# A change to a kernel

A Trainium2 kernel in Tile. Each change is traced through the code before it is run; then its result is given, and at the end why.

## The inputs

From the reference program:

~~~python
D_MODEL = 2048
BATCH = 1
SEQ = 2048
DEPTH = 1
DEC_BATCH = 8
DEC_SEQ = 8
PAST_LEN = 16384
PAGE_SIZE = 128
D_MIX = D_MODEL
LRU_WIDTH = D_MIX // 2
LRU_HEADS = 8
LRU_HEAD_DIM = LRU_WIDTH // LRU_HEADS
LRU_C = 8.0
CONV_WIDTH = 4
SGU_WIDTH = D_MIX - LRU_WIDTH
SGU_HEADS = 8
SGU_HEAD_DIM = SGU_WIDTH // SGU_HEADS
CHUNK = 128
PROJ_WIDTH = 2 * LRU_WIDTH + 3 * SGU_WIDTH
EPS = 1e-6
kernel_name = "hymba_rglru_chunk_sgu_decode_step"
_drawn_inputs = setup_inputs
def setup_inputs(seed: int = 0) -> dict:
    key = jax.random.key(seed)
    ks = jax.random.split(key, 20)
    f32 = jnp.float32
    a_c = jax.random.uniform(ks[9], (DEPTH, LRU_WIDTH), f32, 0.9, 0.999)
    a = a_c ** (1.0 / LRU_C)
    lam = jnp.log(a) - jnp.log1p(-a)
    return {
        "x_prompt": jax.random.normal(ks[0], (BATCH, SEQ, D_MODEL), f32),
        "x_sample": jax.random.normal(ks[1], (DEC_BATCH, DEC_SEQ, D_MODEL), f32),
        "state_rglru_conv": jax.random.normal(ks[2], (DEPTH, DEC_BATCH, CONV_WIDTH - 1, LRU_WIDTH), f32),
        "state_rglru_h": 0.5 * jax.random.normal(ks[3], (DEPTH, DEC_BATCH, LRU_WIDTH), f32),
        "pre_norm_g": 1.0 + 0.02 * jax.random.normal(ks[4], (DEPTH, D_MODEL), f32),
        "post_norm_g": 1.0 + 0.02 * jax.random.normal(ks[5], (DEPTH, D_MODEL), f32),
        "w_in": jax.random.normal(ks[6], (DEPTH, D_MODEL, PROJ_WIDTH), f32) * D_MODEL ** -0.5,
        "conv_w": jax.random.normal(ks[7], (DEPTH, CONV_WIDTH, LRU_WIDTH), f32) * CONV_WIDTH ** -0.5,
        "conv_b": 0.01 * jax.random.normal(ks[8], (DEPTH, LRU_WIDTH), f32),
        "w_rgate": jax.random.normal(ks[10], (DEPTH, LRU_HEADS, LRU_HEAD_DIM, LRU_HEAD_DIM), f32) * LRU_HEAD_DIM ** -0.5,
        "b_rgate": 0.01 * jax.random.normal(ks[11], (DEPTH, LRU_HEADS, LRU_HEAD_DIM), f32),
        "w_igate": jax.random.normal(ks[12], (DEPTH, LRU_HEADS, LRU_HEAD_DIM, LRU_HEAD_DIM), f32) * LRU_HEAD_DIM ** -0.5,
        "b_igate": 0.01 * jax.random.normal(ks[13], (DEPTH, LRU_HEADS, LRU_HEAD_DIM), f32),
        "lru_lambda": lam,
        "sgu_norm_g": 1.0 + 0.02 * jax.random.normal(ks[14], (DEPTH, SGU_WIDTH), f32),
        "w_spatial": jax.random.normal(ks[15], (DEPTH, SGU_HEADS, CHUNK, CHUNK), f32) * CHUNK ** -0.5,
        "b_spatial": 1.0 + 0.02 * jax.random.normal(ks[16], (DEPTH, SGU_HEADS, CHUNK), f32),
        "w_out": jax.random.normal(ks[17], (DEPTH, D_MIX, D_MODEL), f32) * D_MIX ** -0.5,
    }
def setup_inputs(seed=0):
    import zlib
    import numpy as np
    out = dict(_drawn_inputs(seed))
    spreads = {}
    factors = {'post_norm_g': 10.944,
     'b_rgate': 22.653,
     'b_igate': 8.0,
     'sgu_norm_g': 8.181,
     'b_spatial': 14.913}
    for name, (base, spread) in spreads.items():
        noise = np.random.default_rng([zlib.crc32(name.encode()), seed]).standard_normal(out[name].shape)
        drawn = base * np.exp(spread * noise) if base else spread * noise
        out[name] = __import__('jax').numpy.asarray(drawn.astype(out[name].dtype))
    for name, factor in factors.items():
        out[name] = (out[name] * factor).astype(out[name].dtype)
    return out
~~~

## The kernel

This version passes the check below. Parts that the changes do not touch are left out, as marked.

~~~python
from collections import defaultdict
from contextlib import ExitStack
import concourse.bass as bass
import concourse.tile as tile
from concourse import mybir
from concourse.masks import make_identity
from concourse._compat import with_exitstack
F32 = mybir.dt.float32
F32R = mybir.dt.float32r
AF = mybir.ActivationFunctionType
ALU = mybir.AluOpType
AX = mybir.AxisListType
P = 128
D = 2048
KT = D // P
NH = 8
EPS = 1e-6
PROMPT = 2048
NS = 8
LS = 8
SAMP = NS * LS
TP = 512
TH = TP // 2
NG = PROMPT // TP
# ... lines 25 to 27 left out
HALF = KT // 2
Q = 512
W = 1024
DW = 516
CUTS = [slice(0, 256), slice(256, 512), slice(512, 1024)]
HOIST = 50
SPREAD = (2, 5, 8, 11)
LOOK = 3
# ... lines 36 to 43 stand in the diff
    PSUM = bass.MemoryType.PSUM
    cp = ctx.enter_context(tc.tile_pool(name="cp", bufs=1))
    wp = ctx.enter_context(tc.tile_pool(name="wp", bufs=3))
    mp = ctx.enter_context(tc.tile_pool(name="mp", bufs=2))
    dp = ctx.enter_context(tc.tile_pool(name="dp", bufs=13))
    hp = ctx.enter_context(tc.tile_pool(name="hp", bufs=1, space=bass.MemoryType.DRAM))
    ps_g = ctx.enter_context(tc.tile_pool(name="ps_g", bufs=6, space=PSUM))
    ps_a = ctx.enter_context(tc.tile_pool(name="ps_a", bufs=2, space=PSUM))
    first = ExitStack()
    zp = first.enter_context(tc.tile_pool(name="zp", bufs=KT))
    gp = first.enter_context(tc.tile_pool(name="gp", bufs=1))
    bp = first.enter_context(tc.tile_pool(name="bp", bufs=14))
    def blk(name, dt=F32):
        return bp.tile([P, T0 + 3], dt, tag="blk", name=name)
    def dbl(name, dt=F32):
        return dp.tile([P, 2, DW], dt, tag="dbl", name=name)
# ... lines 60 to 72 left out
    side = nc.gpsimd
    def load_consts():
# ... lines 75 to 86 left out
        later(nc.gpsimd.dma_start(bsb, bass.AP(tensor=b.tensor, offset=b.offset, ap=[[0, P], [P, NH], [1, P]])))
# ... lines 88 to 92 left out
    def decay_rate():
        lam = cv[:, C_LAM:C_LAM + NH]
        t = [gp.tile([P, NH], F32, name=f"lm{i}") for i in range(5)]
        later(nc.vector.tensor_scalar(t[0], lam, -1.0, 0.0, op0=ALU.mult, op1=ALU.max))
        later(nc.scalar.activation(t[1], lam, AF.Abs))
        nc.scalar.activation(t[1], t[1], AF.Exp, scale=-1.0)
        nc.vector.tensor_scalar(t[2], t[1], 2.0, None, op0=ALU.add)
# ... lines 100 to 102 left out
        nc.vector.tensor_scalar(t[4], t[3], 1.0 / 21.0, None, op0=ALU.mult)
        for n in range(19, 1, -2):
            nc.vector.scalar_tensor_tensor(t[4], t[4], 1.0 / n, t[3], op0=ALU.add, op1=ALU.mult)
        nc.vector.scalar_tensor_tensor(t[4], t[4], 1.0, t[2], op0=ALU.add, op1=ALU.mult)
        nc.vector.scalar_tensor_tensor(t[4], t[4], 2.0, t[0], op0=ALU.mult, op1=ALU.add)
        pos = cp.tile([P, NH], F32, name="rate_p")
        neg = cp.tile([P, NH], F32, name="rate_n")
        nc.vector.tensor_scalar(pos, t[4], 8.0, None, op0=ALU.mult)
        nc.vector.tensor_scalar(neg, t[4], -8.0, None, op0=ALU.mult)
# ... lines 112 to 116 left out
    state = {}
    def rsqrt_small(ss, n, out, name):
        w = ss.shape[-1]
        s = mp.tile([P, 2, 8], F32, tag="rsm", name=f"rsm{name}")
        m, q = s[:ss.shape[0], 0, :w], s[:ss.shape[0], 1, :w]
        nc.vector.tensor_scalar(m, ss, 1.0 / n, EPS, op0=ALU.mult, op1=ALU.add)
# ... lines 123 to 126 left out
        nc.vector.tensor_scalar(q, q, -0.5, 1.5, op0=ALU.mult, op1=ALU.add)
        nc.vector.tensor_mul(out, out, q)
    def split(src, hi, lo, scale=None):
        if scale is None:
            nc.scalar.activation(hi, src, AF.Copy)
            nc.vector.tensor_sub(lo, src, hi.bitcast(F32))
        else:
            nc.scalar.activation(hi, src, AF.Copy, scale=scale)
            nc.vector.scalar_tensor_tensor(lo, src, scale, hi.bitcast(F32), op0=ALU.mult, op1=ALU.subtract)
    queue = []
    done = {"load": 0, "hi": 0, "lo": 0}
    def cuts_of(n):
        return CUTS if n < 2 else [slice(0, W)]
    def load_one(n):
        key, src = queue[n]
        src = src()
        raw = wp.tile([P, W], F32, tag="wraw", name="wraw" + "_".join(str(x) for x in key))
        for sl in cuts_of(n):
            nc.sync.dma_start(raw[:, sl], src[:, sl])
        state["raw", key] = raw
    def hi_one(n):
        key = queue[n][0]
        raw = state["raw", key]
        h = wp.tile([P, W], F32R, tag="wh", name="wh" + "_".join(str(x) for x in key))
        for sl in cuts_of(n):
            nc.scalar.activation(h[:, sl], raw[:, sl], AF.Copy)
        state["wh", key] = h
    def lo_one(n):
        key = queue[n][0]
        raw, h = state.pop(("raw", key)), state.pop(("wh", key))
        l = wp.tile([P, W], F32R, tag="wl", name="wl" + "_".join(str(x) for x in key))
        for sl in cuts_of(n):
            nc.vector.tensor_sub(l[:, sl], raw[:, sl], h[:, sl].bitcast(F32))
# ... lines 160 to 177 left out
    def quadrants(unit):
        kind, j, u = unit
        if kind == "c":
            return {"B11": cm_src("w_in", j, 0), "B21": cm_src("w_in", j, 1),
                    "B12": cm_src("w_in", j + 1, 0), "B22": cm_src("w_in", j + 1, 1)}
        return {"B11": tm_src(kind, 2 * j, u), "B21": tm_src(kind, 2 * j, 4 + u),
                "B12": tm_src(kind, 2 * j + 1, u), "B22": tm_src(kind, 2 * j + 1, 4 + u)}
    sums = {}
    def make_sums(unit):
# ... lines 187 to 189 left out
        for b in ("B11", "B12", "B22", "B21"):
            t[b] = flat(dbl(f"p{b}{nm}"), W)
            side.dma_start(t[b], src[b])
        def put(k, x):
            sums[unit, k] = hp.tile([P, W], F32, name=f"{k}_{nm}")
            side.dma_start(sums[unit, k], x)
        nc.vector.tensor_add(t["B11"], t["B11"], t["B12"])
        put("P1", t["B11"])
        nc.vector.tensor_add(t["B12"], t["B12"], t["B22"])
        put("P3", t["B12"])
        nc.vector.tensor_add(t["B22"], t["B22"], t["B11"])
        put("P2", t["B22"])
        nc.vector.tensor_add(t["B21"], t["B21"], t["B22"])
        put("P4", t["B21"])
# ... lines 204 to 207 left out
    def row_rstd(acc, name):
        st = mp.tile([P, 5], F32, tag="rsS", name=f"rsS{name}")
        rt = mp.tile([P, 5], F32, tag="rsT", name=f"rsT{name}")
        rb = (mp if name[0] == "o" else gp).tile([P, T0], F32, tag=f"rsB{name}", name=f"rsB{name}", bufs=1)
# ... lines 212 to 216 left out
        with tc.high_priority(offset=HOIST):
# ... lines 218 to 220 left out
        with tc.high_priority(offset=HOIST):
            nc.vector.memset(st[:, 4:5], 0.0)
        with tc.high_priority(offset=HOIST):
            nc.vector.tensor_mul(dg[:SAMP, TP:T0], p2[:SAMP, :SAMP], ident[:SAMP, :SAMP])
        with tc.high_priority(offset=HOIST):
            nc.vector.reduce_sum(st[:, :4], d4, axis=AX.X)
        with tc.high_priority(offset=HOIST):
            nc.vector.reduce_sum(st[:SAMP, 4:5], dg[:SAMP, TP:T0], axis=AX.X)
        with tc.high_priority(offset=HOIST):
# ... lines 230 to 235 left out
        with tc.high_priority(offset=HOIST):
# ... lines 237 to 239 left out
        with tc.high_priority(offset=HOIST):
            nc.vector.tensor_copy(rb[:, :TP], p)
        with tc.high_priority(offset=HOIST):
# ... lines 243 to 245 left out
        with tc.high_priority(offset=HOIST):
# ... lines 247 to 250 left out
    def add_squares(key, k, src, name, dve=False):
# ... lines 252 to 283 left out
    def is_v(job):
        return job[0] == "v"
# ... lines 286 to 294 left out
        job, i = piece
# ... lines 296 to 303 left out
        job, i = piece
# ... lines 305 to 334 left out
    def on_xr(job):
        _, h = job
        xr = blk(f"xr0_{h}")
# ... lines 338 to 351 left out
    def gate_weights(g, hp_):
# ... lines 353 to 356 left out
    def gate_weights_split(g, hp_):
# ... lines 358 to 388 left out
        state[kind, h] = s
    def lru0(hs):
        t = T0
        R, I, A, C, X = {}, {}, {}, {}, {}
# ... lines 393 to 405 left out
        for h in hs:
# ... lines 407 to 411 left out
            tmp = mp.tile([P, NS], F32, tag="ah", name=f"ah{h}")
# ... lines 413 to 422 left out
            nc.vector.tensor_mul(X[h], X[h], state.pop(("gr", h))[:, :t])
# ... lines 424 to 426 left out
    def on_v0(job):
        _, b = job
# ... lines 429 to 432 left out
        for c, p in enumerate(banks(job)):
# ... lines 434 to 437 left out
            nc.scalar.activation(v[:n, :Q], p[:n], AF.Gelu_apprx_tanh, scale=state["rxT"][:n, c:c + 1])
            state["vn", c, b] = v
        for c in range(NC0):
            n = min(P, T0 - c * P)
            s = blk(f"vq0_{c}_{b}")
            nc.scalar.activation(s[:n, :Q], state["vn", c, b][:n, :Q], AF.Square, accum_out=ss[:n, c, b:b + 1])
    def norm_v0():
        ss = state["vss"]
        sv = mp.tile([P, 5], F32, tag="vsv", name="vsv0")
        rv = mp.tile([P, 5], F32, tag="vrv", name="vrv0")
        nc.vector.tensor_add(sv, ss[:, :, 0], ss[:, :, 1])
        rsqrt_small(sv, NH * P, rv, "v0")
        for c in range(NC0):
            n = min(P, T0 - c * P)
            for b in range(2):
                v = state["vn", c, b]
                nc.vector.tensor_scalar(v[:n, :Q], v[:n, :Q], rv[:n, c:c + 1], None, op0=ALU.mult)
        gs = a["sgu_g"]
        for b in range(2):
            gb = blk(f"gb{b}")[:SAMP, :Q]
            nc.gpsimd.dma_start(gb, bass.AP(tensor=gs.tensor, offset=gs.offset + b * Q, ap=[[0, SAMP], [1, Q]]))
            nc.vector.tensor_mul(gb, gb, state["vn", 4, b][:SAMP, :Q])
            nc.gpsimd.dma_start(a["o_v"][:, b * Q:(b + 1) * Q], gb)
    def on_u0(job):
        _, j = job
# ... lines 463 to 465 left out
        nc.scalar.activation(u[:, :T0], u[:, :T0], AF.Gelu_apprx_tanh)
        nc.gpsimd.tensor_mul(u[:, :T0], u[:, :T0], state.pop(("gs", h))[:, :T0])
# ... lines 468 to 475 left out
    def spatial_dve(h, p, s):
        b = bsb[:, h:h + 1, :].to_broadcast([P, TP // P, P])
        nc.vector.scalar_tensor_tensor(s.rearrange("p (c t) -> p c t", t=P),
                                       p.rearrange("p (c t) -> p c t", t=P), col(C_SG, h), b,
                                       op0=ALU.mult, op1=ALU.add)
    def spatial0(h):
# ... lines 482 to 489 left out
        nc.vector.scalar_tensor_tensor(s[:, TP:t].rearrange("p (s l) -> p s l", s=NS),
                                       p2[:, :SAMP].rearrange("p (s l) -> p s l", s=NS),
                                       col(C_SG, h), b2, op0=ALU.mult, op1=ALU.add)
        u = state.pop(("u", h))
        nc.vector.tensor_mul(u[:, :t], u[:, :t], s[:, :t])
        if h < 6:
            sp = hp.tile([P, T0], F32, name=f"cat0_{NH + h}")
            side.dma_start(sp, u[:, :t])
# ... lines 498 to 500 left out
    def on_out0(job):
        _, j = job
        o = blk(f"o0_{j}") if j < 11 else flat(dbl(f"o0_{j}"), T0)
        for p, of, n in cm_banks(job):
# ... lines 505 to 507 left out
        side.dma_start(sp, o[:, :T0])
        state["o0", j] = sp
    def finish0_load(j):
        o = state["fin", j] = flat(dbl(f"fo0_{j}"), T0)
        side.dma_start(o, state.pop(("o0", j)))
    def finish0_scale(j):
        o = state["fin", j]
        nc.vector.scalar_tensor_tensor(o, o, col(C_POST, j), state["roB"], op0=ALU.mult, op1=ALU.mult)
    def finish0_add(j):
        side.dma_start(state["fin", j], a["x0"][j], accum_op=ALU.add)
    def finish0_store(j):
        side.dma_start(a["y0"][j], state.pop(("fin", j)))
    def stat_load(g, n):
        c, b = divmod(n, 2)
        x = flat(dbl(f"xs{g}_{c}_{b}"), W)
        side.dma_start(x, a[f"xt{g}"][c * P:(c + 1) * P, b * W:(b + 1) * W])
        state["xs", g, n] = x
    def stat_sum(g, n):
        c, b = divmod(n, 2)
        if n == 0:
            state["xss", g] = mp.tile([P, 4, 2], F32, tag="xss", name=f"xss{g}")
        x = state.pop(("xs", g, n))
        nc.scalar.activation(x, x, AF.Square, accum_out=state["xss", g][:, c, b:b + 1])
    def stat_rstd(g):
        sv = mp.tile([P, 4], F32, tag="xsv", name=f"xsv{g}")
        rt = mp.tile([P, 4], F32, tag="xrt", name=f"xrt{g}")
        nc.vector.reduce_sum(sv, state["xss", g], axis=AX.X)
        rsqrt_small(sv, D, rt, f"x{g}")
        state["xd", g] = d = dbl(f"xd{g}")
# ... lines 537 to 545 left out
    def z_raw(g, j):
        x = dbl(f"xr{g}_{j}")
        side.dma_start(x[:, :, :TP], a[f"x{g}"][2 * j:2 * j + 2].rearrange("k p t -> p k t"))
        state["R", g, j] = x
    def z_norm(g, j, rows=(0, 1)):
        x = state["R", g, j]
        for i in rows:
            nc.vector.scalar_tensor_tensor(x[:, i, :TP], x[:, i, :TP], col(C_PRE, 2 * j + i), state["rB", g],
                                           op0=ALU.mult, op1=ALU.mult)
    def parts(key, j):
        lo, hi = state[(*key, j)], state.get((*key, 4 + j))
        q = {"A11": lo[:, :, :TH], "A21": lo[:, :, TH:TP]}
        if hi is not None:
            q["A12"], q["A22"] = hi[:, :, :TH], hi[:, :, TH:TP]
        return q
    PLACE = {"A11": "A11", "A22": "A22", "E": "A22", "A12": "A12", "D3": "A21", "D1": "A11", "F": "A12"}
    def pre(key, c, j):
        q = parts(key, j)
        if c == "D3":
            nc.vector.tensor_sub(q["A21"], q["A11"], q["A21"])
        elif c == "E":
            nc.vector.tensor_add(q["A22"], q["A21"], q["A22"])
        elif c == "D1":
            nc.vector.tensor_sub(q["A11"], q["A11"], q["A22"])
        elif c == "F":
            nc.vector.tensor_sub(q["A12"], q["A12"], q["A22"])
    def z_hi(key, c, j):
        nm = "".join(str(x) for x in key)
        t = (zhi if c in ("A11", "A22") else zlo).tile([P, 2, 2, TH], F32R, tag=f"z{c}", name=f"{nm}{c}_{j}")
        nc.scalar.activation(t[:, 0], parts(key, j)[PLACE[c]], AF.Copy)
# ... lines 576 to 579 left out
    def mm_quad(unit_pair, r, p, bk):
        h, l = state["w", unit_pair]
        out = bk[:, p * TH:(p + 1) * TH]
        cont = PROD[r] in ("B21", "B22")
        for kk in range(HALF):
            t = state["Z", ACTS[r], kk // 2]
            zh, zl = t[:, 0, kk % 2], t[:, 1, kk % 2]
            wh, wl = h[:, kk * P:(kk + 1) * P], l[:, kk * P:(kk + 1) * P]
            for n_pass, (w, zz) in enumerate(((wh, zh), (wh, zl), (wl, zh))):
                nc.tensor.matmul(out, w, zz, start=(not cont and p == 0 and kk == 0 and n_pass == 0),
                                 stop=(kk == HALF - 1 and n_pass == 2), skip_group_check=True)
    def mm_wide(key, r, u, bks):
        h, l = state["w", key]
        cont = PROD[r] in ("B21", "B22")
        for kl in range(2):
            kk = 2 * u + kl
            t = state["Z", ACTS[r], kk // 2]
            wh, wl = h[:, kl * Q:(kl + 1) * Q], l[:, kl * Q:(kl + 1) * Q]
            for b in range(2):
                zh, zl = (t[:, i, kk % 2, b * P:(b + 1) * P] for i in range(2))
                for n_pass, (zz, w) in enumerate(((zh, wh), (zh, wl), (zl, wh))):
                    nc.tensor.matmul(bks[b], zz, w, start=(not cont and kk == 0 and n_pass == 0),
                                     stop=(kk == HALF - 1 and n_pass == 2), skip_group_check=True)
    BANK = {"B11": "a", "P4": "e", "P2": "b", "B21": "a", "P3": "c", "P1": "d", "B22": "d"}
    def evac(r, bk, tmp, put):
# ... lines 605 to 619 stand in the diff
    early, tasks, late = defaultdict(list), defaultdict(list), defaultdict(list)
    def at2(s, f, *args):
        tasks[s].append((f, *args))
    def quad(g, name, unit_pairs, put):
        bks, tmp = {}, {}
        def mm(r, p, key):
            b = BANK[PROD[r]]
            if p == 0 and b not in bks:
                bks[b] = bank(f"q{g}{name}{b}")
            mm_quad(key, r, p, bks[b])
# ... lines 630 to 636 stand in the diff
                key = (g, *u, k)
                steps2.append((mm, r, p, key))
            early[len(steps2)].append((take_product, r))
    def wide(g, name, kind, q, put):
        bks, tmp = {}, {}
        def mm(r, u, key):
            b = BANK[PROD[r]]
            if u == 0 and b not in bks:
                bks[b] = [bank(f"w{g}{name}{b}{i}") for i in range(2)]
            mm_wide(key, r, u, bks[b])
# ... lines 647 to 656 stand in the diff
            for i in range(2):
                early[len(steps2) + (i if k != "P1" else 0)].append((take_product, r, i))
    def take(dst, ps, other, op, func=None):
        if op is None:
            nc.scalar.activation(dst, ps, func or AF.Copy)
            return
# ... lines 663 to 679 stand in the diff
            state["xc", g, hp_] = dbl(f"xc{g}_{hp_}")
        xr, xc = state["xr", g, hp_][:, i], state["xc", g, hp_][:, i]
        nc.scalar.activation(xc[:, :TP], xr[:, :TP], AF.Identity, bias=col(C_CB, hp_ + i), scale=col(C_CW, hp_ + i))
    def conv_tap(g, hp_, i, k):
        xr, xc = state["xr", g, hp_][:, i], state["xc", g, hp_][:, i]
        nc.vector.scalar_tensor_tensor(xc[:, :TP], xr[:, k:k + TP], col(C_CW + 8 * k, hp_ + i), xc[:, :TP],
                                       op0=ALU.mult, op1=ALU.add)
        if i == 1 and k == 3:
            nc.vector.tensor_copy(ccar[:, hp_:hp_ + 2, :], state.pop(("xr", g, hp_))[:, :, TP:TP + 3])
# ... lines 689 to 691 left out
    def gate_hi(g, hp_):
        xh = dbl(f"xch{g}_{hp_}", F32R)
        nc.scalar.activation(xh[:, :, :TP], state["xc", g, hp_][:, :, :TP], AF.Copy)
        state["xh", g, hp_] = xh
    def gate_lo(g, hp_):
        xl = dbl(f"xcl{g}_{hp_}", F32R)
# ... lines 698 to 700 left out
    def gate_mm(g, hp_, w):
        xh, xl = state["xh", g, hp_], state["xl", g, hp_]
        ws = slice(w * P, (w + 1) * P)
        for i in range(2):
            w2h, w2l = state["gw", hp_ + i]
            state["gp", i] = p = aux(f"g{w}_{g}_{hp_ + i}")
            for n_pass, (ww, xx) in enumerate(((w2h, xh), (w2h, xl), (w2l, xh))):
                nc.tensor.matmul(p, ww[:, ws], xx[:, i, :TP], start=n_pass == 0, stop=n_pass == 2)
    def gate_sig(g, hp_, w):
        nm, b = (("r", C_BR), ("i", C_BI))[w]
        t = state[nm, g, hp_] = dbl(f"{nm}{g}_{hp_}")
        for i in range(2):
            nc.scalar.activation(t[:, i, :TP], state.pop(("gp", i)), AF.Sigmoid, bias=col(b, hp_ + i))
    def lru_tanh(g, hp_):
        R, t = state["r", g, hp_], dbl(f"t{g}_{hp_}")
# ... lines 716 to 722 left out
    def lru_sq(g, hp_):
        q = state["q", g, hp_] = dbl(f"q{g}_{hp_}")
        nc.scalar.activation(q[:, :, :TP], state["r", g, hp_][:, :, :TP], AF.Square)
    def lru_mult(g, hp_):
        t = state["t", g, hp_][:, :, :TP]
        nc.vector.scalar_tensor_tensor(t, state.pop(("q", g, hp_))[:, :, :TP], 1.0, t, op0=ALU.add, op1=ALU.mult)
    def mul(dst, src):
        d = state[dst][:, :, :TP]
        nc.vector.tensor_mul(d, d, state[src][:, :, :TP])
    def lru_scan(g, hp_, i):
        h = hp_ + i
        X = state["xc", g, hp_]
        nc.vector.tensor_tensor_scan(X[:, i, :TP], state["r", g, hp_][:, i, :TP], state["i", g, hp_][:, i, :TP],
                                     hcar[:, h:h + 1], op0=ALU.mult, op1=ALU.add)
        nc.vector.tensor_copy(hcar[:, h:h + 1], X[:, i, TP - 1:TP])
    def lru_end(g, hp_):
        mul(("xc", g, hp_), ("gr", g, hp_))
# ... lines 740 to 746 stand in the diff
                if (half, 0) not in fresh:
# ... lines 748 to 757 stand in the diff
        return put
    def norm_v(g):
        sv = mp.tile([P, 4], F32, tag="vsv", name=f"vsv{g}")
        rv = state["rv", g] = mp.tile([P, 4], F32, tag="vrv", name=f"vrv{g}")
        nc.vector.reduce_sum(sv, state["vss", g], axis=AX.X)
        rsqrt_small(sv, NH * P, rv, f"v{g}")
    def scale_v(g, b):
        for c in range(4):
# ... lines 766 to 779 stand in the diff
    def spatial_take(g, hp_, i):
        if i == 0:
            state["s", g, hp_] = dbl(f"s{g}_{hp_}")
        spatial_dve(hp_ + i, state["sp"], state["s", g, hp_][:, i, :TP])
    def end_u(g, hp_):
        mul(("u", g, hp_), ("gs", g, hp_))
# ... lines 786 to 792 stand in the diff
                if half not in fresh:
# ... lines 794 to 807 stand in the diff
                state["osp", g, half, qq] = sp
        return put
    def out_rstd(g):
        sv = mp.tile([P, 4], F32, tag="osv", name=f"osv{g}")
# ... lines 812 to 834 stand in the diff
    def finish_store(g, half, qq):
        side.dma_start(rows("y", g, half, qq), state.pop(("fin", g, half, qq))[:, :, :Q])
    def last_finish(g, c, qq):
# ... lines 838 to 844 stand in the diff
    for hp_ in range(0, NH, 2):
        jobs += [("xr", hp_), ("xr", hp_ + 1), ("gr", NH + hp_), ("gr", NH + hp_ + 1)]
    jobs += [("v", 0), ("v", 1)]
    for h in range(0, NH, 2):
        jobs += [("gs", 4 * NH + h), ("gs", 4 * NH + h + 1), ("u", 2 * NH + h), ("u", 2 * NH + h + 1)]
    jobs += [("out", j) for j in range(KT)]
    steps = []
    for job in jobs:
        kind, j = job
        pcs = [(job, i) for i in range(KT // 2 if is_v(job) else 2)]
        if job == ("xr", 0):
            other = ("xr", 1)
            steps += [[pcs[0], (other, 0)], [pcs[1]], [(other, 1)]]
        elif job == ("xr", 1):
            continue
        else:
            steps += [[p] for p in pcs]
    for s in steps:
        for job, i in s:
            kind, j = job
            if is_v(job):
# ... lines 866 to 868 left out
            queue.append(((0, *job, i), src))
    XG = [[("c", h, 0), ("c", NH + h, 0)] for h in range(0, NH, 2)]
    UG = [[("c", 2 * NH + h, 0), ("c", 4 * NH + h, 0)] for h in range(0, NH, 2)]
    for g in range(1, NG):
        def add_quad(us):
            for k in PROD:
                for u in us:
                    queue.append(((g, *u, k), prod_src(u, k)))
        def add_wide(kind, q):
            for k in PROD:
                for u in range(4):
                    queue.append(((g, kind, q, u, k), prod_src((kind, q, u), k)))
# ... lines 881 to 887 left out
    pos_of = {key: n for n, (key, _) in enumerate(queue)}
    handlers = {"xr": on_xr, "gr": on_silu, "gs": on_silu, "v": on_v0, "u": on_u0, "out": on_out0}
    mid = {}
    plan = {job: [(handlers[job[0]], job)] for job in jobs}
    def at(job, f, *args):
        plan[job].append((f, *args))
    f0, f1, f2 = jobs[:3]
    plan[f0], plan[f1] = [], []
    plan[f2] = [(norm_a, "x")]
    mid[jobs[3]] = [(norm_b, "x")] + [(handlers[f[0]], f) for f in (f0, f1, f2)] + [(gate_in0, 0), (gate_in0, 1)]
    for hp_ in range(0, NH, 2):
        i = jobs.index(("gr", NH + hp_ + 1))
        if hp_ == 0:
            i += 1
        else:
            at(jobs[i - 1], gate_in0, hp_)
            at(jobs[i - 1], gate_in0, hp_ + 1)
        plan[jobs[i]] = [(gate_mm0, hp_), (gate_mm0, hp_ + 1)] + plan[jobs[i]]
        at(jobs[i + 1], lru0, (hp_, hp_ + 1))
    at(("v", 1), norm_v0)
    for h in range(NH - 2):
        at(("gs", 4 * NH + h + 2), spatial0, h)
# ... lines 910 to 922 stand in the diff
    z_load(0)
    make_identity(nc, ident)
    nc.vector.memset(ones, 1.0)
    warm = cp.tile([P, 1], F32, name="warm")
    nc.scalar.activation(warm, ones[:, :1], AF.Copy)
    prep_to(1)
    for k in range(KT):
        for n in (1, 2) if k == 0 else range(k + 2, min(k + 3, KT)):
            z_load(n)
        z_do(k)
        for n, kk in ((2, 0), (3, 5), (4, 9)):
            if k == kk:
# ... lines 935 to 941 stand in the diff
        for job, i in step:
            if i == 0:
                for f, *args in mid.get(job, []):
                    f(*args)
            if i == (KT // 2 - 1 if is_v(job) else 1):
                for f, *args in plan[job]:
                    f(*args)
    nc.gpsimd.dma_start(a["o_cs"], ncs)
    nc.gpsimd.dma_start(a["o_hs"], nhs)
    first.close()
    zlo = ctx.enter_context(tc.tile_pool(name="zlo", bufs=4, reuse_waits="tile"))
    zhi = ctx.enter_context(tc.tile_pool(name="zhi", bufs=4, reuse_waits="tile"))
    for c in ACTS:
        for j in range(4):
            if c == "E":
                pre(("R", 1), "D3", j)
            if c in ("E", "D1", "F"):
                pre(("R", 1), c, j)
            z_hi(("R", 1), c, j)
            z_lo(("R", 1), c, j)
    def combine(key, c, j, s):
        at2(s, z_hi, key, c, j)
        at2(s + 1, z_lo, key, c, j)
    for g in range(1, NG):
        G = len(steps2)
        V, U, O, R2 = G + 56, G + 84, G + 140, G + 168
# ... lines 968 to 975 stand in the diff
                at2(e + 1 + m // 2, conv_tap, *k, m // 3, 1 + m % 3)
            at2(e + 4, gate_hi, *k)
            at2(e + 5, gate_lo, *k)
            at2(e + 6, act, ("gr", *k), AF.Silu)
            late[e + 6].append((gate_mm, *k, 0))
            at2(e + 7, gate_sig, *k, 0)
            late[e + 8].append((gate_mm, *k, 1))
# ... lines 983 to 985 left out
            for t, (f, *args) in zip(ts, ((mul, ("i", *k), ("xc", *k)), (lru_exp, *k), (lru_sq, *k), (lru_mult, *k),
                                          (act, ("t", *k), AF.Sqrt), (mul, ("i", *k), ("t", *k)),
                                          (lru_scan, *k, 0), (lru_scan, *k, 1), (lru_end, *k))):
                at2(e + t, f, *args)
        wide(g, "v", "w_v", 0, put_v(g))
        if g == 1:
            for j in range(KT):
                t = 4 + 3 * j // 2 if j < 10 else V + 11 + 2 * (j - 10)
                at2(t, finish0_load, j)
                t = max(t + 3, 9)
                at2(t, finish0_scale, j)
# ... lines 997 to 1008 stand in the diff
        for n, us in enumerate(UG):
            quad(g, f"ug{n}", us, put_ug(g, 2 * n))
            e, k = len(steps2), (g, 2 * n)
            for i in range(2):
                late[e - 10 + 2 * i].append((spatial_prod, *k, i))
                at2(e - 9 + 2 * i, spatial_take, *k, i)
            at2(e + 1, act, ("u", *k), AF.Gelu_apprx_tanh)
            at2(e + 2, mul, ("u", *k), ("s", *k))
            at2(e + 3, act, ("gs", *k), AF.Silu)
            at2(e + 4, end_u, *k)
# ... lines 1019 to 1040 stand in the diff
        if g + 1 < NG:
            for n in range(8):
                at2(O + 2 + 3 * n // 2, stat_load, g + 1, n)
                at2(O + 5 + 3 * n // 2, stat_sum, g + 1, n)
            at2(O + 18, stat_rstd, g + 1)
            late[O + 19].append((stat_spread, g + 1))
            at2(O + 20, stat_take, g + 1)
            for j in range(8):
                at2(O + 18 + j, z_raw, g + 1, j)
                for i in range(2):
                    at2(O + 22 + 2 * j + i, z_norm, g + 1, j, (i,))
            key = ("R", g + 1)
            for j in range(4):
# ... lines 1054 to 1067 stand in the diff
    with tc.manual_schedule():
        for s in range(len(steps2) + 4):
            upto("load", base + s + LOADS)
            upto("hi", base + s + LOOK)
            for f, *args in early[s] + tasks[s]:
                f(*args)
            upto("lo", base + s + LOOK)
            if s < len(steps2):
                f, *args = steps2[s]
                f(*args)
            for f, *args in late[s]:
# ... lines 1079 to 1085 stand in the diff
    nc.gpsimd.dma_start(a["o_hp"], hcar)
def _layout(inp):
    import numpy as np
    f = {k: np.asarray(v) for k, v in inp.items()}
    xs = f["x_sample"].reshape(SAMP, D)
    xpr = f["x_prompt"][0]
    ins = {}
    for g in range(NG):
# ... lines 1094 to 1104 left out
    def wrow(w):
        n = w.shape[1] // Q
        return np.ascontiguousarray(w.reshape(KT // 2, 2, P, n, Q).transpose(3, 0, 2, 1, 4))
# ... lines 1108 to 1124 left out
def kernel(**inputs):
# ... lines 1126 to 1133 left out
    outs = {f"y{g}": (TP, D) if g else (KT, P, T0) for g in range(NG)}
    outs.update(o_cp=(P, NH, 3), o_hp=(P, NH), o_cs=(P, NH, NS, 3), o_hs=(P, NH, NS), o_v=(SAMP, NH * P))
# ... lines 1136 to 1140 left out
    y0 = r["y0"].reshape(D, T0).T
    yp = np.concatenate([y0[:TP]] + [r[f"y{g}"] for g in range(1, NG)], axis=0)[None]
    ysm = y0[TP:].reshape(NS, LS, D)
# ... lines 1144 to 1149 left out
~~~

## The check

Each version is built for the chip and then run in the instruction-level simulator with its race detector on. The run must end, and the outputs must be finite and agree with the reference within bounds. A version can fail by a data race, a semaphore race, a deadlock, NaN or inf, wrong values, a read of memory that it has not written, or a refusal by the build. The simulator fills memory that was never written with NaN and refuses most reads of bytes that still belong to an earlier tile. Tile gives a tile its slot at its first write; tiles of one tag take their slots in the order in which the code first writes them, while other ready work may be reordered; a deadlock over slots is found when the kernel is built.

## Change 1, to the kernel above

~~~diff
--- before.py
+++ after.py
@@ -36,8 +36,8 @@
 LOADS = 6
 C_PRE, C_POST, C_CW, C_CB, C_BR, C_BI, C_LAM, C_SG = 0, 16, 32, 64, 72, 80, 88, 96
 C_N = 104
-PROD = ["B11", "P4", "P2", "B21", "P3", "P1", "B22"]
-ACTS = ["A11", "A22", "E", "A12", "D3", "D1", "F"]
+PROD = ["B11", "P4", "B21", "P2", "P1", "P3", "B22"]
+ACTS = ["A11", "A22", "A12", "E", "D1", "D3", "F"]
 @with_exitstack
 def hybrid_layer(ctx: ExitStack, tc: tile.TileContext, a):
     nc = tc.nc
@@ -605,15 +605,16 @@
         k = PROD[r]
         if k == "B11":
             nc.scalar.activation(tmp["U"], bk["a"], AF.Copy)
+        elif k == "B21":
+            put(0, 0, bk["a"], None, None)
         elif k == "P2":
             nc.vector.tensor_sub(tmp["U"], bk["b"], tmp["U"])
-        elif k == "B21":
-            put(0, 0, bk["a"], None, None)
+        elif k == "P1":
+            nc.scalar.activation(tmp["D"], bk["d"], AF.Copy)
         elif k == "P3":
-            nc.vector.tensor_sub(tmp["W"], tmp["U"], bk["c"])
-            put(0, 1, bk["e"], tmp["W"], ALU.subtract)
-        elif k == "P1":
-            put(1, 1, bk["d"], tmp["W"], ALU.add)
+            w = put(0, 1, tmp["U"], bk["c"], ALU.subtract, False)
+            put(1, 1, w, tmp["D"], ALU.add)
+            put(0, 1, bk["e"], w, ALU.subtract)
         elif k == "B22":
             put(1, 0, bk["d"], tmp["U"], ALU.add)
     steps2 = []
@@ -630,7 +631,7 @@
         def take_product(r):
             if r == 0:
                 t = dbl(f"uw{g}{name}")
-                tmp.update(U=t[:, 0, :TP], W=t[:, 1, :TP])
+                tmp.update(U=t[:, 0, :TP], D=t[:, 1, :TP])
             evac(r, bks, tmp, put)
         for r, k in enumerate(PROD):
             for p, u in enumerate(unit_pairs):
@@ -647,10 +648,10 @@
         def take_product(r, i):
             if i == 0 and r == 0:
                 tmp["U"] = dbl(f"U{g}{name}")
-            elif i == 0 and PROD[r] == "P3":
-                tmp["W"] = dbl(f"W{g}{name}")
+            elif i == 0 and PROD[r] == "P1":
+                tmp["D"] = dbl(f"D{g}{name}")
             evac(r, {x: y[i] for x, y in bks.items()}, {x: y[:, i, :TP] for x, y in tmp.items()},
-                 lambda n, half, ps, other, op: put(n, half, i, ps, other, op, tmp))
+                 lambda n, half, *args: put(n, half, i, tmp, *args))
         for r, k in enumerate(PROD):
             for u in range(4):
                 steps2.append((mm, r, u, (g, kind, q, u, k)))
@@ -663,17 +664,21 @@
         nc.vector.tensor_tensor(dst, ps, other, op=op)
         if func is not None:
             nc.scalar.activation(dst, dst, func)
+    def two(x):
+        return x if isinstance(x, list) or x is None else [x[:, :TH], x[:, TH:]]
+    def take_two(dst, ps, other, op):
+        for i in range(2):
+            take(dst[i], two(ps)[i], None if other is None else two(other)[i], op)
+        return dst
     def put_xg(g, hp_):
-        def put(n, half, ps, other, op):
+        def put(n, half, ps, other, op, last=True):
             if n == 0 and half == 0:
                 xr = state["xr", g, hp_] = dbl(f"xr{g}_{hp_}")
                 state["gr", g, hp_] = dbl(f"gr{g}_{hp_}")
                 nc.vector.tensor_copy(xr[:, :, :3], ccar[:, hp_:hp_ + 2, :])
             xr, gr = state["xr", g, hp_], state["gr", g, hp_]
             sl = slice(half * TH, (half + 1) * TH)
-            o = (lambda i: None) if other is None else (lambda i: other[:, i * TH:(i + 1) * TH])
-            take(xr[:, n, 3 + half * TH:3 + (half + 1) * TH], ps[:, :TH], o(0), op)
-            take(gr[:, n, sl], ps[:, TH:], o(1), op)
+            return take_two([xr[:, n, 3 + half * TH:3 + (half + 1) * TH], gr[:, n, sl]], ps, other, op)
         return put
     def conv_first(g, hp_, i):
         if i == 0:
@@ -740,7 +745,7 @@
         state["C", g, hp_ // 2] = state["xc", g, hp_]
     def put_v(g):
         fresh = {}
-        def put(n, half, i, ps, other, op, tmp):
+        def put(n, half, i, tmp, ps, other, op, last=True):
             if ("vss", g) not in state:
                 state["vss", g] = mp.tile([P, 4, 2], F32, tag="vss", name=f"vss{g}")
             if n == 0:
@@ -748,10 +753,12 @@
                     fresh[half, 0] = dbl(f"vn{g}_{half}")
                 t = fresh[half, 0]
             else:
-                t = tmp["U" if half == 0 else "W"]
+                t = tmp["U" if half == 0 else "D"]
             c = 2 * half + i
             v = t[:, i, :Q]
-            take(v, ps, other, op, AF.Gelu_apprx_tanh)
+            take(v, ps, other, op, AF.Gelu_apprx_tanh if last else None)
+            if not last:
+                return v
             state["vn", c, n] = v
             s = mp.tile([P, Q], F32, tag="junk", name=f"vq{g}_{c}_{n}", bufs=1)
             nc.scalar.activation(s, v, AF.Square, accum_out=state["vss", g][:, c, n:n + 1])
@@ -766,14 +773,12 @@
             v = state["vn", c, b]
             nc.vector.tensor_scalar(v, v, state["rv", g][:, c:c + 1], None, op0=ALU.mult)
     def put_ug(g, hp_):
-        def put(n, half, ps, other, op):
+        def put(n, half, ps, other, op, last=True):
             if n == 0 and half == 0:
                 state["u", g, hp_], state["gs", g, hp_] = dbl(f"u{g}_{hp_}"), dbl(f"gs{g}_{hp_}")
             u, gs = state["u", g, hp_], state["gs", g, hp_]
             sl = slice(half * TH, (half + 1) * TH)
-            o = (lambda i: None) if other is None else (lambda i: other[:, i * TH:(i + 1) * TH])
-            take(u[:, n, sl], ps[:, :TH], o(0), op)
-            take(gs[:, n, sl], ps[:, TH:], o(1), op)
+            return take_two([u[:, n, sl], gs[:, n, sl]], ps, other, op)
         return put
     def spatial_prod(g, hp_, i):
         state["sp"] = spatial_pe(hp_ + i, str(g))
@@ -786,7 +791,7 @@
         state["C", g, 4 + hp_ // 2] = state["u", g, hp_]
     def put_o(g, q):
         fresh = {}
-        def put(n, half, i, ps, other, op, tmp):
+        def put(n, half, i, tmp, ps, other, op, last=True):
             if ("oss", g) not in state:
                 state["oss", g] = mp.tile([P, 4, 4], F32, tag="oss", name=f"oss{g}")
             if n == 0:
@@ -794,14 +799,18 @@
                     fresh[half] = dbl(f"o{g}_{q}_{half}")
                 t = fresh[half]
             else:
-                t = tmp["U" if half == 0 else "W"]
+                t = tmp["U" if half == 0 else "D"]
             c, qq = 2 * half + i, 2 * q + n
             o = t[:, i, :Q]
             take(o, ps, other, op)
+            if not last:
+                return o
             s = mp.tile([P, Q], F32, tag="junk", name=f"oq{g}_{c}_{qq}", bufs=1)
             nc.scalar.activation(s, o, AF.Square, accum_out=state["oss", g][:, c, qq:qq + 1])
             if g == NG - 1:
                 state["o", g, c, qq] = o
+            elif q == 1:
+                state["fin", g, half, qq] = t
             elif i == 1:
                 sp = hp.tile([P, 2, Q], F32, name=f"o{g}_{qq}_{half}")
                 side.dma_start(sp, t[:, :, :Q])
@@ -812,23 +821,23 @@
         state["ors", g] = mp.tile([P, 4], F32, tag="ors", name=f"ors{g}")
         nc.vector.reduce_sum(sv, state["oss", g], axis=AX.X)
         rsqrt_small(sv, D, state["ors", g], f"o{g}")
-    def load_gq(g, qq):
-        gq = mp.tile([P, Q], F32, tag="gq", name=f"gq{g}_{qq}", bufs=1)
+    def load_gq(g, q):
+        gq = state["gq", q] = dbl(f"gq{g}_{q}")
         pg = a["post_g"]
-        side.dma_start(gq, bass.AP(tensor=pg.tensor, offset=pg.offset + qq * Q, ap=[[0, P], [1, Q]]))
-        state["gq"] = gq
+        nc.sync.dma_start(gq[:, :, :Q], bass.AP(tensor=pg.tensor, offset=pg.offset + 2 * q * Q,
+                                                ap=[[0, P], [Q, 2], [1, Q]]))
+    def gq(qq):
+        return state["gq", qq // 2][:, qq % 2, :Q]
     def rows(name, g, half, qq):
         return a[f"{name}{g}"][half * TH:(half + 1) * TH, qq * Q:(qq + 1) * Q].rearrange("(b p) c -> p b c", p=P)
     def finish_load(g, half, qq):
-        if half == 0:
-            load_gq(g, qq)
         o = state["fin", g, half, qq] = dbl(f"fo{g}_{half}_{qq}")
         side.dma_start(o[:, :, :Q], state.pop(("osp", g, half, qq)))
     def finish_scale(g, half, qq):
         o = state["fin", g, half, qq]
         for i in range(2):
             c = 2 * half + i
-            nc.vector.scalar_tensor_tensor(o[:, i, :Q], o[:, i, :Q], state["ors", g][:, c:c + 1], state["gq"],
+            nc.vector.scalar_tensor_tensor(o[:, i, :Q], o[:, i, :Q], state["ors", g][:, c:c + 1], gq(qq),
                                            op0=ALU.mult, op1=ALU.mult)
     def finish_add(g, half, qq):
         side.dma_start(state["fin", g, half, qq][:, :, :Q], rows("xt", g, half, qq), accum_op=ALU.add)
@@ -838,7 +847,7 @@
         o = state["o", g, c, qq]
         x = dbl(f"lx{g}_{c}_{qq}")[:, 0, :Q]
         nc.sync.dma_start(x, a[f"xt{g}"][c * P:(c + 1) * P, qq * Q:(qq + 1) * Q])
-        nc.vector.scalar_tensor_tensor(o, o, state["ors", g][:, c:c + 1], state["gq"], op0=ALU.mult, op1=ALU.mult)
+        nc.vector.scalar_tensor_tensor(o, o, state["ors", g][:, c:c + 1], gq(qq), op0=ALU.mult, op1=ALU.mult)
         nc.vector.tensor_add(x, x, o)
         nc.sync.dma_start(a[f"y{g}"][c * P:(c + 1) * P, qq * Q:(qq + 1) * Q], x)
     jobs = []
@@ -910,13 +919,19 @@
     end = ("u", 3 * NH - 1)
     plan[end] = ([(cz_do, range(8))] + plan[end]
                  + [(spatial0, NH - 2), (cz_do, range(8, 14)), (spatial0, NH - 1), (cz_do, range(14, 16))])
+    by_step = defaultdict(list)
+    clock, when = 0.0, []
+    for s in steps:
+        when.append(clock)
+        clock += sum(6.8 if is_v(job) else 6.3 for job, _ in s)
     for n, u in enumerate(units):
-        at(jobs[5 + (4 * n) // 3], make_sums, u)
+        t = 60 + 20.5 * n
+        by_step[next(i for i, x in enumerate(when) if x >= t)].append((make_sums, u))
     for n in range(8):
         at(("out", 8 + n // 4), stat_load, 1, n)
-        at(("out", 8 + n // 4), stat_sum, 1, n)
+        at(("out", 9 + n // 4), stat_sum, 1, n)
     for f in (stat_rstd, stat_spread, stat_take):
-        at(("out", 10), f, 1)
+        at(("out", 11), f, 1)
     for j in range(8):
         at(("out", 10 + j // 2), z_raw, 1, j)
         at(("out", 12 + j // 3), z_norm, 1, j)
@@ -935,7 +950,9 @@
                 prep_to(n)
     pos, neg = decay_rate()
     wst, wss, bsb, st_c, st_h = load_consts()
-    for step in steps:
+    for n, step in enumerate(steps):
+        for f, *args in by_step[n]:
+            f(*args)
         job, i = step[0]
         prep_to(pos_of[(0, *job, i)] + LOOK)
         gemm(step)
@@ -968,8 +985,8 @@
         for n, us in enumerate(XG):
             quad(g, f"xg{n}", us, put_xg(g, 2 * n))
             e, k = len(steps2), (g, 2 * n)
-            at2(e - 10, gate_weights, *k)
-            at2(e - 5, gate_weights_split, *k)
+            at2(e - 8, gate_weights, *k)
+            at2(e - 3, gate_weights_split, *k)
             at2(e, conv_first, *k, 0)
             at2(e + 1, conv_first, *k, 1)
             for m in range(6):
@@ -997,12 +1014,19 @@
                 at2(t + 1, finish0_add, j)
                 at2(t + 4, finish0_store, j)
         else:
-            for n in range(8):
-                t, k = G + 3 + 3 * n // 2, (g - 1, n % 2, n // 2)
-                at2(t, finish_load, *k)
-                at2(t + 3, finish_scale, *k)
-                at2(t + 4, finish_add, *k)
-                at2(t + 7, finish_store, *k)
+            at2(G - 1, load_gq, g - 1, 1)
+            for n in range(4):
+                k = (g - 1, (1, 1, 0, 0)[n], (3, 2, 2, 3)[n])
+                at2(G + 4 + n, finish_scale, *k)
+                at2(G + 5 + n, finish_add, *k)
+                at2(G + 10 + n, finish_store, *k)
+            at2(G + 8, load_gq, g - 1, 0)
+            for n in range(4):
+                k = (g - 1, n % 2, n // 2)
+                at2(G + 5 + n, finish_load, *k)
+                at2(G + 11 + n, finish_scale, *k)
+                at2(G + 12 + n, finish_add, *k)
+                at2(G + 17 + n, finish_store, *k)
         at2(U + 2, norm_v, g)
         at2(U + 3, scale_v, g, 0)
         at2(U + 5, scale_v, g, 1)
@@ -1019,22 +1043,17 @@
         B, key = O - 14, ("C", g)
         for j in range(4):
             combine(key, "A11", j, B + 3 + j)
-        for j, s in enumerate((B + 7, B + 7, B + 8, O + 5)):
-            combine(key, "A22", j, s)
-        for j, s in enumerate((B + 9, B + 11, B + 13, O + 2)):
-            at2(s - 1, pre, key, "D3", j)
-        for j, s in enumerate((B + 9, B + 11, B + 13, O + 6)):
+            combine(key, "A22", j, (B + 7, B + 7, B + 8, O + 5)[j])
+            at2((B + 8, B + 10, B + 12, O + 2)[j], pre, key, "D3", j)
+            combine(key, "A12", j, (B + 9, B + 11, B + 12, O + 6)[j])
+            s = (B + 10, B + 13, O + 1, O + 7)[j]
             at2(s, pre, key, "E", j)
             combine(key, "E", j, s + 1)
-        for j, s in enumerate((O + 1, O + 3, O + 5, O + 7)):
-            combine(key, "A12", j, s)
-        for j, s in enumerate((O + 7, O + 8, O + 8, O + 9)):
-            combine(key, "D3", j, s)
-        for j in range(4):
-            at2(O + 9 + j, pre, key, "D1", j)
-            combine(key, "D1", j, O + 10 + j)
-            at2(O + 13 + j, pre, key, "F", j)
-            combine(key, "F", j, O + 14 + j)
+            at2(O + 8 + j, pre, key, "D1", j)
+            combine(key, "D1", j, O + 9 + j)
+            combine(key, "D3", j, O + 13 + j)
+            at2(O + 17 + j, pre, key, "F", j)
+            combine(key, "F", j, O + 18 + j)
         for q in range(2):
             wide(g, f"o{q}", "w_or", q, put_o(g, q))
         at2(len(steps2) + 2, out_rstd, g)
@@ -1054,14 +1073,16 @@
                 combine(key, "A11", j, R2 + 2 + j)
                 combine(key, "A22", j, R2 + 8 + j)
                 at2(R2 + 10 + j, pre, key, "D3", j)
-                at2(R2 + 12 + j, pre, key, "E", j)
-                combine(key, "E", j, R2 + 13 + j)
-                combine(key, "A12", j, R2 + 16 + j)
+                combine(key, "A12", j, R2 + 12 + j)
+                at2(R2 + 14 + j, pre, key, "E", j)
+                combine(key, "E", j, R2 + 16 + j)
                 at2(R2 + 18 + j, pre, key, "D1", j)
-                combine(key, "D3", j, R2 + 19 + j)
-                combine(key, "D1", j, R2 + 22 + j)
-                at2(R2 + 22 + j, pre, key, "F", j)
+                combine(key, "D1", j, R2 + 19 + j)
+                combine(key, "D3", j, R2 + 23 + j)
+                at2(R2 + 21 + j, pre, key, "F", j)
                 combine(key, "F", j, R2 + 26 + j)
+    for q in range(2):
+        at2(len(steps2) - 3 + 2 * q, load_gq, NG - 1, q)
     late[4].append((norm_a, "o"))
     late[7].append((norm_b, "o"))
     base = pos_of[steps2[0][3]]
@@ -1079,7 +1100,6 @@
                 f(*args)
     g = NG - 1
     for qq in (0, 1, 2, 3):
-        load_gq(g, qq)
         for c in range(4):
             last_finish(g, c, qq)
     nc.gpsimd.dma_start(a["o_cp"], ccar)
~~~

### Trace

1. Hunks in order.
- `PROD`/`ACTS`: product order becomes B11, P4, B21, P2, P1, P3, B22, with matching acts. Touches the weight queue and the `ps_g` bank order.
- `evac`: P1 is copied to `tmp["D"]`; P3 does three `put` calls, the first with `last=False`.
- `quad`/`wide`: `W` becomes `D`; the `put` arguments are reordered.
- `two`, `take_two`, `put_xg`, `put_ug`: accept lists and return destinations.
- `put_v`, `put_o`: return early when not `last`; `put_o` keeps the `q == 1` tiles in `state["fin", ...]`.
- `load_gq`: moves from `mp` to tag `dbl`, on the sync queue, both quarters in one tile.
- `finish_scale`, `last_finish`: use `gq(qq)`; `finish_load` no longer calls `load_gq`.
- `by_step`: new placement of `make_sums`; the stat steps from `stat_sum` on shift by one job.
- Gate weights move to `e - 8` and `e - 3`; the finish tables, z tables and final `load_gq` calls are rewritten.

2. Arithmetic. Before: U = b−U, W = U−c, results e−W, d+W, and (d+B22)+U. Now `w = put(0, 1, tmp["U"], bk["c"], ALU.subtract, False)` is U−c in the destination of (0,1). Then `put(1, 1, w, tmp["D"], ALU.add)` gives W plus the P1 copy, and `put(0, 1, bk["e"], w, ALU.subtract)` gives e−W in place. The results are the same. Each vector operation has at most one PSUM input (c or e), and w with D are both SBUF tiles starting at partition 0. That satisfies the Trainium skill's PSUM page, which allows a VectorE instruction one PSUM tensor input.

3. Signatures. In a quad, w is a list of two APs and `two` passes it through; `None` is guarded in `take_two`. In a wide, the lambda supplies `i` and the outer `tmp`, so `put(n, half, i, tmp, ps, other, op, last)` binds correctly. For (1,1), `tmp["D"][:, i, :Q]` is both destination and `other`, which is elementwise in place. In `put_v`, `last=False` passes no Gelu, so w stays raw. `xr` and `gr` are created by (0,0) at B21, before P3 writes them.

4. Accumulation. Does B22 still add on P1? Both use bank d. `cont` suppresses `start` for B21 and B22, and P3 between them uses c, another bank. B11 is copied to U before B21 touches a: in a wide, B11 runs at steps 0–3, its copies at 4 and 5, B21 at 8. P1 is copied at step 20, B22 starts at 24. VectorE and ScalarE accesses leave the written bits alone, as the PSUM page states, so the sums continue.

5. PSUM slots, wide, six buffers. a0,a1 are written at 0; e0,e1 at 4; b0,b1 at 12, filling six. d at 16 needs two: a was read at 12 and 13. c at 20 needs two: b was read at 16 and 17, while e stays until the P3 evacuation at 24 and 25. If slots were a strict ring, c would wait for e and e for c. But allocation is from a free pool, and the passing code already keeps `("C", g, j)` tiles in `dbl` across many later first writes, which a 13-slot ring could not do. So c takes b's slots. The next wide's a at 28 finds c and e free.

6. Z tiles for C, B = O−14. The last quad reads act r at B+2r and B+2r+1. Rewrites: A11 from B+3 (last read B+1), A22 from B+7 (B+3), A12 from B+9 (B+5), E from B+11 (B+7), D1 from O+9, D3 from O+13, F from O+18 (B+13). Consumption is at O+4r+j. For j=3: A22 low O+6 against O+7; A12 low O+7 against O+11; E low O+9 against O+15; D1 low O+13 against O+19; D3 low O+17 against O+23; F low O+22 against O+27. Every write is emitted before its read.

7. In-place sources. `C` 7 is finished by `end_u` at O+4; A22 is taken at O+5. E's overwrite of A22 at O+7 follows A22's low part at O+6 and D3 at O+2. D1 overwrites A11 at O+8, after A11's low parts. F overwrites A12 from O+17 and needs only E. For R, the writes at R2+2, 8, 12, 16, 19, 23, 26 (+j) follow reads at R2+0, 4, 8, 12, 16, 20, 24 (+j). The last F part, R2+30 = G'+2, precedes its use at G'+12. The initial loop over `ACTS` also runs E before D1 and F, and D1 only after A11.

8. `dbl` slots around O. At O+12: C 8, U, the half-0 tile and two stat tiles give 12; `stat_sum` 5 is registered before `stat_load` 7. At O+25: R 8, U, D and the half-1 tile give 11, plus possibly one for `rB`, whose allocation is left out. At R2+24: R 8, U, D and two halves give 12. At G'−1, `load_gq` meets hi 4, lo at most 1, and four kept tiles, so 10. These fit 13.

9. `dbl` at the next G'. At G'+8: kept 4, loaded 4, `gq` 1 (the earlier one ended at G'+7), uw, xr, gr give 12. `gate_weights` at e−8 = G'+6 adds whatever it takes; with one tile the total is 13. `gate_weights_split` at G'+11 follows the store at G'+10. The bodies of both are left out, so this remains a tight point; nothing printed exceeds 13, and the moves from e−10 and e−5 delay their demand.

10. Finish data. (1,3) is D, (1,2) and (0,2) the fresh tiles, (0,3) is U, complete at G'+1. `out_rstd` runs at G'+2 and the first scale at G'+4. `gq` q=1 is loaded at G'−1; q=0 at G'+8 before G'+11. Quarters 0 and 1 still have `osp`. The `gq` AP is [P,2,Q] on both sides. At the end eight o tiles and two `gq` leave three slots for `lx`; `len(steps2)-1` lies inside the loop.

11. Stage 0. Step time totals about 714. The former index 5+4n/3 fits 28 units, so the last t is 613.5, which lands at out 8 with a step found. That is before stat and z loads take slots, and all sums precede the stage-two loads that need them. `stat_sum` 0–3 runs before `stat_load` 4–7 at out 9. `stat_take` at out 11 precedes `z_norm` at out 12.

12. Weighing. No value, ordering or operand fault follows from printed lines. The riskiest new access is P3's bank c while e is still live, closed by b's evacuation at steps 16 and 17 with free-pool slots. The residual risk is a build deadlock over `dbl` near G'+8 to G'+11, resting on unseen gate-weight lines. A pass is forecast.

Verdict before the run: it passes the check (chance of passing: 71 in 100).

### Result

The version passed the check. It also gave the right result on a Trainium2 chip.

## Why change 1 passed

A near version deadlocked:

~~~text
DeadlockException: Deadlock detected!
Tile gs3_0_22579 (needed by I-22581, InstActivation from kernel.py::662) is waiting for a slot of tag 'dbl' of pool 'dp' (bufs=13); all of that tag's slots are held by D3v_22192, U3v_21836, gq2_0_20036, gq2_1_19721, s3_0_22546, u3_0_22578, uw3ug0_22429, vn3_0_22027, vn3_1_22269, xc3_0_20247, xc3_2_20750, xc3_4_21251, xc3_6_21752.
Tile wraw3_c_16_0_B22_22614 (needed by I-22615, InstDMACopy from kernel.py::145) is waiting for a slot of tag 'wraw' of pool 'wp' (bufs=3); all of that tag's slots are held by wraw3_c_16_0_P3_22538, wraw3_c_32_0_P1_22503, wraw3_c_32_0_P3_22574.
[cut]
~~~

From that version to this one:

~~~diff
--- before.py
+++ after.py
@@ -1082,4 +1082,6 @@
                 at2(R2 + 21 + j, pre, key, "F", j)
                 combine(key, "F", j, R2 + 26 + j)
+    for q in range(2):
+        at2(len(steps2) - 3 + 2 * q, load_gq, NG - 1, q)
     late[4].append((norm_a, "o"))
     late[7].append((norm_b, "o"))
~~~

The easy place to break is the lifetime of the `gq` tiles, now in the 13-slot tag `dbl`. For g = 3 the loop calls `load_gq` with `g - 1`, giving gq2_1 and gq2_0, whose last intended use is `finish_scale` at G+7 and G+14. But `last_finish` also reads `gq(qq)`, that is `state["gq", qq // 2]`, after the whole scheduled loop. `at2(len(steps2) - 3 + 2 * q, load_gq, NG - 1, q)` rebinds both entries to fresh tiles late, so the gq2 tiles end early.

The near version lacks exactly that loop. `last_finish` then reads gq2 itself, so both tiles stay live to the end. The message shows it: gs3_0_22579 wants a slot while gq2_0_20036 and gq2_1_19721 sit among the 13 holders. The other eleven are D3v, U3v, s3_0, u3_0, uw3ug0, two vn3 and four xc3 tiles. Without the gq2 pair, gs3_0 is the twelfth. The stalled wraw3 load is likely a consequence.

The rule, from the message and the code: a tile holds its slot until its last use, and `dbl` has 13. The earlier kernel kept `gq` in its own tag of `mp` and called `load_gq(g, qq)` in the final loop, so `dbl` carried none.

The trace in hindsight. The forecast was right. The pass rested on steps 8 to 10, the `dbl` counts, with step 5 for PSUM. The count has a gap: it covers O, R2 and G', but not the first ug quad of the last group, where the near version stalls with `vn`, `U`, `D` and `xc` tiles live. Step 10 mentions the late `load_gq` only as lying inside the loop, without saying that it frees gq2. Step 9 assumed one tile for `gate_weights`, whose body is left out; the pass settles that the demand fits there. It also settles the possible `rB` slot in step 8 and the free-pool reading of PSUM slots in step 5.

To carry over. When a change moves a reused constant tile into a shared slot tag, find the last reader through each state key, including code after the main loop, and count that tag's live tiles across the whole span up to that reader.
